# A change to a kernel

A Trainium2 kernel in raw Bass. Each change is traced through the code before it is run; then its result is given, and at the end why.

## The inputs

From the reference program:

~~~python
D_MODEL = 1024
BATCH = 1
SEQ = 1024
DEPTH = 1
DEC_BATCH = 8
DEC_SEQ = 8
PAST_LEN = 4096
PAGE_SIZE = 128
N_META = 16
N_HEADS = 8
QK_NOPE = 64
QK_ROPE = 32
QK_HEAD = QK_NOPE + QK_ROPE
V_HEAD = D_MODEL // N_HEADS
Q_LORA = 3 * D_MODEL // 8
KV_LORA = D_MODEL // 4
POOL_WIDTH = D_MODEL // 2
POOL_WINDOWS = (2, 4, 8, 16)
POOL_GROUPS = len(POOL_WINDOWS)
POOL_GROUP_WIDTH = POOL_WIDTH // POOL_GROUPS
POOL_GROUP_OUT = D_MODEL // POOL_GROUPS
POOL_STATE = max(POOL_WINDOWS) - 1
D_FF = 4 * D_MODEL
ROPE_BASE = 10000.0
EPS = 1e-6
Q_BLOCK = 128
SCALE = QK_HEAD ** -0.5
IN_WIDTHS = (POOL_WIDTH, Q_LORA, KV_LORA, QK_ROPE, 2 * D_MODEL)
D_IN = sum(IN_WIDTHS)
IN_SPLITS = tuple(int(s) for s in np.cumsum(IN_WIDTHS)[:-1])
kernel_name = "hybrid_pool_mla_decoder_step"
_drawn_inputs = setup_inputs
def setup_inputs(seed: int = 0) -> dict:
    key = jax.random.key(seed)
    ks = jax.random.split(key, 26)
    n_pages = PAST_LEN // PAGE_SIZE
    n_used = DEC_BATCH * n_pages
    n_phys = n_used + n_used // 4
    f32 = jnp.float32
    def nrm(k, shape, scale):
        return jax.random.normal(k, shape, f32) * scale
    def gain(k, n):
        return 1.0 + 0.1 * jax.random.normal(k, (n,), f32)
    page_table = jax.random.permutation(ks[5], n_phys)[:n_used].reshape(DEC_BATCH, n_pages).astype(jnp.int32)
    return {
        "x_prompt": nrm(ks[0], (BATCH, SEQ, D_MODEL), 1.0),
        "x_sample": nrm(ks[1], (DEC_BATCH, DEC_SEQ, D_MODEL), 1.0),
        "cache_kv_latent": nrm(ks[2], (n_phys, PAGE_SIZE, KV_LORA), 1.0),
        "cache_k_rope": nrm(ks[3], (n_phys, PAGE_SIZE, QK_ROPE), 1.0),
        "state_pool": nrm(ks[4], (DEC_BATCH, POOL_STATE, POOL_WIDTH), 1.0),
        "page_table": page_table,
        "meta_tokens": nrm(ks[6], (N_META, D_MODEL), 1.0),
        "g_attn": gain(ks[7], D_MODEL),
        "w_in": nrm(ks[8], (D_MODEL, D_IN), D_MODEL ** -0.5),
        "g_q_lat": gain(ks[9], Q_LORA),
        "w_uq": nrm(ks[10], (Q_LORA, N_HEADS * QK_HEAD), Q_LORA ** -0.5),
        "g_kv_lat": gain(ks[11], KV_LORA),
        "g_qn_nope": gain(ks[12], QK_NOPE),
        "g_qn_rope": gain(ks[13], QK_ROPE // 2),
        "w_uk": nrm(ks[14], (KV_LORA, N_HEADS, QK_NOPE), KV_LORA ** -0.5),
        "g_kn_nope": gain(ks[15], QK_NOPE),
        "g_kn_rope": gain(ks[16], QK_ROPE // 2),
        "w_uv": nrm(ks[17], (KV_LORA, N_HEADS, V_HEAD), KV_LORA ** -0.5),
        "w_pool_map": nrm(ks[18], (POOL_GROUPS, POOL_GROUP_WIDTH, POOL_GROUP_OUT), POOL_GROUP_WIDTH ** -0.5),
        "pool_scale": gain(ks[19], D_MODEL),
        "w_o": nrm(ks[20], (D_MODEL, D_MODEL), D_MODEL ** -0.5),
        "g_mlp": gain(ks[21], D_MODEL),
        "w_ff1": nrm(ks[22], (D_MODEL, D_FF), D_MODEL ** -0.5),
        "w_ff2": nrm(ks[23], (D_FF, D_MODEL), D_FF ** -0.5),
    }
def setup_inputs(seed=0):
    import zlib
    import numpy as np
    out = dict(_drawn_inputs(seed))
    spreads = {}
    factors = {'cache_kv_latent': 4.093,
     'cache_k_rope': 7.526,
     'g_q_lat': 8.0,
     'g_qn_nope': 8.0,
     'g_qn_rope': 8.0,
     'g_kn_nope': 8.0,
     'g_kn_rope': 8.0}
    for name, (base, spread) in spreads.items():
        noise = np.random.default_rng([zlib.crc32(name.encode()), seed]).standard_normal(out[name].shape)
        drawn = base * np.exp(spread * noise) if base else spread * noise
        out[name] = __import__('jax').numpy.asarray(drawn.astype(out[name].dtype))
    for name, factor in factors.items():
        out[name] = (out[name] * factor).astype(out[name].dtype)
    return out
~~~

## The kernel

This version passes the check below. Parts that the changes do not touch are left out, as marked.

~~~python
from contextlib import ExitStack
import numpy as np
import concourse.bass as bass
from concourse import mybir
from concourse.alu_op_type import AluOpType as ALU
ACT = mybir.ActivationFunctionType
F32 = mybir.dt.float32
F32R = mybir.dt.float32r
I32 = mybir.dt.int32
AX = mybir.AxisListType
RMAX = bass.bass_isa.ReduceOp.max
P = 128
D = 1024
KD = D // P
SEQ = 1024
# ... lines 16 to 19 left out
TS = NSEQ * NNEW
# ... lines 21 to 29 left out
FF = 4096
# ... lines 31 to 41 left out
EPS = 1e-6
NEG = -1e30
TOK = SEQ + TS
TOKM = TOK + META
FB = 256
# ... lines 47 to 57 left out
def allocator(nc, ctx):
    def sb(name, shape, dt=F32):
        return ctx.enter_context(nc.sbuf_tensor(name, list(shape), dt))
    def sem(name):
        return nc.alloc_semaphore(name)
    return sb, sem
def stage_allocator(nc, ctx):
    ctx.enter_context(nc.cleanup_on_exit())
    return allocator(nc, ctx)
def row(ap):
    return ap.rearrange("(a n) -> a n", a=1)
def col(ap):
    return ap.rearrange("(n a) -> n a", a=1)
def three_pass(nc, out, lh, ll, rh, rl, first, last):
    nc.tensor.matmul(out, lh, rh, start=first, stop=False)
    nc.tensor.matmul(out, lh, rl, start=False, stop=False)
    return nc.tensor.matmul(out, ll, rh, start=False, stop=last)
def f32(ap):
    return ap.bitcast(F32)
def load_constants(nc, A, C):
    with ExitStack() as ctx:
        sb, sem = stage_allocator(nc, ctx)
# ... lines 80 to 82 left out
        block = ctx.enter_context(nc.Block())
# ... lines 84 to 98 left out
        def _(pool):
            nc.gpsimd.memset(C["ident"][:], 0.0).then_inc(zeroed, 1)
            pool.wait_ge(zeroed, 1)
            nc.gpsimd.affine_select(out=C["ident"][:], in_=C["ident"][:], compare_op=ALU.not_equal, fill=1.0,
                                    base=0, pattern=[[-1, P]], channel_multiplier=1)
        @block.vector
        def _(dve):
            dve.wait_ge(const_in, 16 * 15)
            nc.vector.tensor_tensor(C["gqk"][:], gq[:, 0:1], gq[:, 1:2], ALU.mult)
            nc.vector.tensor_tensor(C["gqk_rope"][:], C["gr"][:, 0:1], C["gr"][:, 1:2], ALU.mult)
def front(nc, A, C, ps, tag, tiles, wlh, wll, w_uq, w_uk, cT, qT, kT, qk, ckr, WR):
    N = len(tiles)
    NP = min(2, N)
    with ExitStack() as ctx:
        sb, sem = stage_allocator(nc, ctx)
        n = lambda s: f"{tag}_{s}"
        x = sb(n("x"), [P, NP, D])
        xn = sb(n("xn"), [P, D])
        junk = sb(n("junk"), [P, D])
# ... lines 118 to 125 left out
        st = sb(n("st"), [P, N, 96])
        wraw = sb(n("wraw"), [P, WR, LAT])
        x_in = [sem(n(f"x_in{i}")) for i in range(2)]
        w_in = [sem(n(f"w_in{i}")) for i in range(WR)]
# ... lines 130 to 136 left out
        block = ctx.enter_context(nc.Block())
# ... lines 138 to 146 left out
        def _(sp):
            for i, (src, r, *_rest) in enumerate(tiles):
                wait_past(sp, s["xnd"], i - 1)
                sp.dma_start(x[0:r, i % 2, :], src).then_inc(x_in[i % 2], 16)
                if i == 0:
                    for k in range(KD):
                        wait_past(sp, wl_done, k - WR + 1)
                        sp.dma_start(wraw[:, k % WR, :], w_lat[:, k, :]).then_inc(w_in[k % WR], 16)
                    sp.dma_start(w_uq[:], A["w_uq"].rearrange("(k p) n -> p k n", p=P)).then_inc(uq_in, 16)
                    sp.dma_start(w_uk[:], A["w_uk"].rearrange("(k p) h d -> p k (h d)", p=P)).then_inc(uq_in, 16)
        @block.gpsimd
        def _(pool):
            for i, (_s, r, _t, _c, _q, c_out, kr_out) in enumerate(tiles):
                pool.wait_ge(s["ropek"], i + 1)
                pool.dma_start(c_out, ckr[0:r, i % 2, 0:KV]).then_inc(out_done[i % 2], 16)
                pool.dma_start(kr_out, ckr[0:r, i % 2, KV:KV + ROPE]).then_inc(out_done[i % 2], 16)
            for j in range(2):
                if N > j:
                    pool.wait_ge(out_done[j], 32 * ((N - j + 1) // 2))
# ... lines 166 to 421 left out
        sb, sem = stage_allocator(nc, ctx)
# ... lines 423 to 432 left out
        block = ctx.enter_context(nc.Block())
        qt_view = lambda s, rc: B["qt"][:, :, rc, s, :].rearrange("p b (h q) -> p b h q", h=H)
        @block.gpsimd
        def _(pool):
            nc.gpsimd.memset(mask[:], 0.0).then_inc(zeroed, 1)
            nc.gpsimd.memset(f32(B["qrz"][:]), 0.0).then_inc(zeroed, 1)
            pool.wait_ge(zeroed, 2)
            nc.gpsimd.affine_select(out=mask[:], in_=mask[:], compare_op=ALU.is_ge, fill=NEG, base=0,
                                    pattern=[[0, H], [1, NNEW]], channel_multiplier=-1).then_inc(masked, 1)
# ... lines 442 to 520 left out
def sample_attention(nc, A, C, ps, B):
    HQ = H * NNEW
    with ExitStack() as ctx:
        sb, sem = stage_allocator(nc, ctx)
# ... lines 525 to 533 left out
        ss = sb("ss", [P, 2, GP * H])
        var = sb("var", [P, 2, GP * H])
        sd = sb("sd", [P, 2, GP * H])
# ... lines 537 to 546 left out
        low = sb("low", [P, 2, GP * HQ])
        group_in = [sem(f"group_in{k}") for k in range(RING)]
        S = {k: sem("sa_" + k) for k in (
            "transposed", "hi", "lo", "kn", "sq", "ssq", "scored", "low", "summed", "krsq", "krss", "krv", "var", "sd", "rinv",
            "scaled", "newcopied", "lmax", "gmax", "shifted", "exp", "prob_hi",
            "prob_lo", "const", "c_hi", "c_lo", "ctx", "ctx_copied", "folded", "rden", "ctxn")}
        block = ctx.enter_context(nc.Block())
# ... lines 554 to 557 left out
            def load(k, lap, g):
                for j in range(GP):
                    page = nc.sync.value_load(C["pages"][0:1, bass.ds(g * GP + j, 1)], min_val=0, max_val=n_phys - 1)
                    sp.dma_start(c_ring[:, k, j, :], cache[bass.ds(page, 1), :, :].rearrange("a p n -> p (a n)")
                                 ).then_inc(group_in[k], 16)
                    sp.dma_start(kr_ring[:, k, j, :], krope[bass.ds(page, 1), :, :].rearrange("a p n -> p (a n)")
                                 ).then_inc(group_in[k], 16)
# ... lines 565 to 570 left out
        def steps(emit):
            def program(eng):
                if emit is pe_step:
                    eng.wait_ge(S["const"], 3)
                for g in range(RING):
                    emit(eng, g, g, 0, lambda x, g=g: 0 <= g - x, True)
                with eng.Fori(1, NG // RING) as lap:
                    for k in range(RING):
                        emit(eng, k, lap * RING + k, lap, lambda x: True, True)
                for g in range(NG, NG + LAG + 1):
                    emit(eng, g % RING, g, g // RING, lambda x, g=g: g - x < NG, False)
            return program
# ... lines 583 to 596 left out
                def high(j):
                    return nc.tensor.matmul(ps[:, 7, 0:KV + 2], prob_hl[:, gi * GP + j].rearrange("p s n -> p (s n)"),
                                            ch[:, kc % 2, j, :], start=gi == 0 and j == 0, stop=gi == GS - 1 and j == GP - 1)
                def low(j):
                    nc.tensor.matmul(ps[0:HQ, 7, 0:KV + 2], prob_hl[:, gi * GP + j, 0, :], cl[:, kc % 2, j, :],
                                     start=False, stop=False)
# ... lines 603 to 615 left out
                        nc.tensor.transpose(ps[:, rc, j * P:(j + 1) * P], c_ring[:, k, j, rc * P:(rc + 1) * P], C["ident"][:])
# ... lines 617 to 796 left out
        def _(dve):
            for j, (t, a, b, value) in enumerate(((ch, KV, KV + 1, 1.0), (ch, KV + 1, KV + 2, 0.0), (cl, KV, KV + 2, 0.0))):
                nc.vector.memset(f32(t[:, :, :, a:b]), value).then_inc(S["const"], 1)
            steps(dve_step)(dve)
# ... lines 801 to 803 left out
        sb, sem = stage_allocator(nc, ctx)
        ctxT = sb("ctxT", [P, 2, NSEQ, H, NNEW])
        uv_in, tp, tc, op = sem("sv_uv"), sem("sv_tp"), sem("sv_tc"), sem("sv_op")
        block = ctx.enter_context(nc.Block())
        @block.sync
        def _(sp):
            sp.dma_start(w_uv[:], A["w_uv"].rearrange("(k p) h d -> p k (h d)", p=P)).then_inc(uv_in, 16)
# ... lines 811 to 825 left out
        def _(dve):
            for rc in range(2):
                dve.wait_ge(tp, rc + 1)
                nc.vector.tensor_copy(ctxT[:, rc].rearrange("p b h q -> p (b h q)"), ps[:, rc, :]).then_inc(tc, 1)
            dve.wait_ge(op, 1)
            nc.vector.tensor_copy(oT8[:].rearrange("p h n -> p (h n)"), ps[:, 2, :])
# ... lines 832 to 856 left out
    side_in, side = {}, []
# ... lines 858 to 871 left out
        sb, sem = stage_allocator(nc, ctx)
# ... lines 873 to 886 left out
        w_in, row_in = sem("pa_w_in"), sem("pa_row_in")
        S = {k: sem("pa_" + k) for k in ("late0", "late", "const", "c_hi", "c_lo", "w_hi", "w_lo", "qk_hi", "k_lo", "q_lo",
                                         "side", "side_read", "v_hi", "top", "ntop", "row_hi", "row_lo",
                                         "scores", "exp", "p_hi", "p_lo", "pv", "rden", "out")}
        block = ctx.enter_context(nc.Block())
# ... lines 892 to 899 left out
        def _(pool):
            nc.gpsimd.memset(late[:], 0.0).then_inc(S["late0"], 1)
            pool.wait_ge(S["late0"], 1)
            nc.gpsimd.affine_select(out=late[:], in_=late[:], compare_op=ALU.is_ge, fill=NEG, base=0,
                                    pattern=[[1, P]], channel_multiplier=-1).then_inc(S["late"], 1)
            for h in range(H):
                src, hi, lo = sources(h)[0]
                pool.wait_ge(S["qk_hi"], 2 * h + 1)
                nc.gpsimd.tensor_tensor(lo[0:QK, h % 2, :], src, f32(hi[0:QK, h % 2, :]),
                                        ALU.subtract).then_inc(S["q_lo"], 1)
        @block.sync
        def _(sp):
            for rc in range(2):
                if rc:
                    sp.wait_ge(S["w_lo"], rc)
                sp.dma_start(w_raw, A["w_uv"].rearrange("(k p) h d -> p k (h d)", p=P)[:, rc, :]).then_inc(w_in, 16)
            for h in range(H):
                sp.wait_ge(S["row_lo"], h + 1)
                sp.dma_start(f32(qh[QK:QK + 1, h % 2, :]), f32(ntop_h[:])).then_inc(row_in, 16)
                sp.dma_start(f32(ql[QK:QK + 1, h % 2, :]), f32(ntop_l[:])).then_inc(row_in, 16)
# ... lines 920 to 957 left out
            nc.vector.tensor_copy(ident_r[:], C["ident"][:]).then_inc(S["const"], 1)
# ... lines 959 to 1059 left out
                        last = nc.tensor.transpose(ps[0:SEQ // P, n % 2, 0:P], ntop[:], C["ident"][:])
# ... lines 1061 to 1089 left out
def norm_transpose(nc, C, ps, tag, tiles, gain, load_gain, dst_h, dst_l, ahead):
    N = len(tiles)
    with ExitStack() as ctx:
        sb, sem = stage_allocator(nc, ctx)
        ring = sb(tag + "_x", [P, 4, D]) if tiles[0][1] is None else None
        xn = sb(tag + "_xn", [P, 2, D])
        junk = sb(tag + "_junk", [P, D])
        st = sb(tag + "_st", [P, N, 4])
        x_in = [sem(f"{tag}_in{i}") for i in range(4)]
        g_in, ahead_in = sem(tag + "_g"), sem(tag + "_ahead")
        S = {k: sem(f"{tag}_{k}") for k in ("ss", "var", "sd", "r", "xn", "tp", "hi", "lo")}
        block = ctx.enter_context(nc.Block())
# ... lines 1102 to 1106 left out
        src = lambda i: ring[:, i % 4, :] if ring is not None else tiles[i][1]
# ... lines 1108 to 1120 left out
        def _(act):
            for i in range(-1, N + 1):
                if i + 1 < N:
# ... lines 1124 to 1128 left out
                    nc.scalar.activation(junk[0:r, :], src(i + 1)[0:r, :], ACT.Square,
                                         accum_out=st[0:r, i + 1, 0:1]).then_inc(S["ss"], 1)
# ... lines 1131 to 1134 left out
                if i >= 1:
                    j = i - 1
                    r, c0 = tiles[j][2:]
# ... lines 1138 to 1143 left out
        def _(dve):
            if load_gain is not None:
                dve.wait_ge(g_in, 16)
            for i in range(-1, N + 1):
# ... lines 1148 to 1161 left out
                if i >= 1:
                    j = i - 1
                    r, c0 = tiles[j][2:]
# ... lines 1165 to 1187 left out
def merge_pieces(A, sb):
    M = {"raw": sb("m_raw", [P, 2, KD, P]), "wpm": sb("wpm", [P, 4, 256]), "pscale": sb("pscale", [P, 8]),
         "prev": sb("prev", [NSEQ * STATE, POOL])}
    w_all = A["w_in"].rearrange("(k p) n -> p k n", p=P)
    first = [(M["raw"][:, c], w_all[:, :, at:at + P]) for c, at in enumerate(merge_chunks()[:2])]
# ... lines 1193 to 1196 left out
def merge(nc, A, C, ps, xh, xl, oT, y, M):
    NB = 3
    groups_m = [(368 * i, 368 * (i + 1)) for i in range(3)]
    groups = [(0, 368), (368, 736), (736, TOK)]
    with ExitStack() as ctx:
        sb, sem = stage_allocator(nc, ctx)
        raw, wpm, pscale, prev = M["raw"], M["wpm"], M["pscale"], M["prev"]
        wh = sb("m_wh", [P, 2, KD, P], F32R)
        wl = sb("m_wl", [P, 2, KD, P], F32R)
# ... lines 1206 to 1211 left out
        tail = sb("tail", [P, 2, POOL])
        w_in = [sem(f"m_w{i}") for i in range(2)]
        S = {k: sem("m_" + k) for k in ("wh", "wl", "proj", "up", "uc", "prevp", "prevc", "pool_d", "chain", "sig",
                                        "poolp", "gp", "ga", "out", "tailp", "tailc", "tailo")}
        block = ctx.enter_context(nc.Block())
# ... lines 1217 to 1220 left out
        def _(sp):
            for c in range(2, NCH):
                sp.wait_ge(S["wl"], c - 1)
                sp.dma_start(raw[:, c % 2], w_all[:, :, cols[c]:cols[c] + P]).then_inc(w_in[c % 2], 16)
            sp.dma_start(y["state_s"][:, 0:STATE - NNEW, :], A["state_pool"][:, NNEW:STATE, :]).then_inc(S["tailo"], 16)
            sp.wait_ge(S["tailc"], 2)
            sp.dma_start(y["state_p"][0], tail[0:STATE, 0, :]).then_inc(S["tailo"], 16)
            for b in range(NSEQ):
                sp.dma_start(y["state_s"][b, STATE - NNEW:STATE, :], tail[NNEW * b:NNEW * (b + 1), 1, :]).then_inc(S["tailo"], 16)
            sp.wait_ge(S["tailo"], 16 * (2 + NSEQ))
# ... lines 1231 to 1264 left out
                        last = nc.tensor.transpose(ps[0:STATE, 6, g * P:(g + 1) * P], uP[:, g, TP - STATE:TP], C["ident"][:])
# ... lines 1266 to 1278 left out
        def _(act):
# ... lines 1280 to 1286 left out
            nc.scalar.activation(uS[:, :, :, 0:STATE],
                                 ps[:, 6, 0:480].rearrange("p (g b s) -> p g b s", g=4, b=NSEQ), ACT.Copy).then_inc(S["prevc"], 1)
            split(1)
            for c in range(NCH):
                b0 = NB * (c % 2)
                act.wait_ge(S["proj"], c + 1)
                if c < 4:
# ... lines 1294 to 1299 left out
                    nc.scalar.activation(uP[:, c, 0:META], ps[:, b0 + 2, TOK - 736:TOKM - 736], ACT.Copy).then_inc(S["uc"], 1)
# ... lines 1301 to 1312 left out
        def _(dve):
# ... lines 1314 to 1318 left out
            def split(c):
                dve.wait_ge(S["wh"], c + 1)
                nc.vector.tensor_tensor(wl[:, c % 2], raw[:, c % 2], f32(wh[:, c % 2]), ALU.subtract).then_inc(S["wl"], 1)
            def window(u, t, lo, out, g, shape):
                src, w, n = u, 1, shape
                cut = (lambda ap, a, b: ap[:, a:b]) if len(u.shape) == 2 else (lambda ap, a, b: ap[:, :, a:b])
                for s in range(g + 1):
                    dst = t[s % 2]
                    link(nc.vector.tensor_tensor(cut(dst, 2 * w - 1, n), cut(src, 2 * w - 1, n), cut(src, w - 1, n - w),
                                                 ALU.add))
                    src, w = dst, 2 * w
                nc.vector.scalar_tensor_tensor(out=out, in0=cut(src, lo, n), scalar=1.0 / w, in1=cut(u, lo, n),
                                               op0=ALU.mult, op1=ALU.subtract).then_inc(S["pool_d"], 1)
# ... lines 1332 to 1342 left out
            for k in range(2):
                dve.wait_ge(S["tailp"], k + 1)
                r = (STATE, TS)[k]
                nc.vector.tensor_copy(tail[0:r, k, :], ps[0:r, 6 + k, :]).then_inc(S["tailc"], 1)
            for j in range(KD):
                if 6 + 2 * j < NCH:
                    split(6 + 2 * j)
                for b, (lo, hi) in enumerate(groups):
                    i = 3 * j + b
                    dve.wait_ge(S["sig"], 2 * j + 1)
                    dve.wait_ge(S["poolp"], i + 1)
                    nc.vector.scalar_tensor_tensor(out=gate[:, 0, lo:hi], in0=ps[:, 6 + i % 2, 0:hi - lo],
                                                   scalar=pscale[:, j:j + 1], in1=gate[:, 0, lo:hi],
                                                   op0=ALU.mult, op1=ALU.mult).then_inc(S["gp"], 1)
                dve.wait_ge(S["sig"], 2 * j + 2)
                nc.vector.tensor_tensor(oT[:, j, :], oT[:, j, :], gate[:, 1, :], ALU.mult).then_inc(S["ga"], 1)
                dve.wait_ge(S["ga"], 2 * j + 1)
                dve.wait_ge(S["gp"], 3 * j + 3)
# ... lines 1361 to 1509 stand in the diff
                pe.wait_ge(S["w2l"], fb + 1)
                pe.wait_ge(S["zl"], 2 * t - 4)
                for i, (tile, half) in enumerate(pieces[n]):
# ... lines 1513 to 1518 stand in the diff
                            last = three_pass(nc, ps[:, bank, :], zh[:, par, a, tc:tc + P], zl[:, par, a, tc:tc + P],
                                              w2h[:, a, out], w2l[:, a, out], a == 0, a == 1)
                    else:
                        both = [zh[:, par, a, tc:tc + 2 * TS] for a in range(2)]
                        nc.tensor.matmul(ps[:, bank, :], both[0], w2h[:, 0, out], start=True, stop=False)
                        for a in range(2):
# ... lines 1525 to 1545 stand in the diff
                for a in range(2):
                    act.wait_ge(S["p1"], 2 * t + (a - 3))
# ... lines 1548 to 1571 stand in the diff
                        nc.vector.tensor_tensor(zh[:, par, a, w:w + TS], z[:, a, w - TS:w], f32(zh[:, par, a, w - TS:w]),
                                                ALU.subtract).then_inc(S["side"], 1)
                        w = w - TS
                        dve.wait_ge(S["side"], side_count(lap, k, a))
                    nc.vector.tensor_tensor(zl[:, par, a, 0:w], z[:, a, 0:w], f32(zh[:, par, a, 0:w]),
                                            ALU.subtract).then_inc(S["zl"], 1)
                    w = width[n]
            if valid(3):
                n = (k - 3) % NGR
                for i, (tile, half) in enumerate(pieces[n]):
                    bank = 4 + (6 * ((k - 3) % LAP) + i) % 4
# ... lines 1583 to 1596 stand in the diff
        ps = whole.enter_context(nc.psum_tensor("ps", [P, 8, 512], F32))
        C = {
            "ident": sb("ident", [P, P]), "rope": sb("rope", [P, INNER_ROPE_TILES * 64]),
            "g_attn": sb("g_attn_b", [P, D]), "g_ql": sb("g_ql_b", [P, QL]), "g_kv": sb("g_kv_b", [P, KV]),
            "gqk": sb("gqk", [QK, 1]), "gr": sb("gr", [ROPE, 2]), "gqk_rope": sb("gqk_rope", [ROPE, 1]),
            "pages": sb("pages", [1, NSEQ * NPAGE], I32),
        }
        load_constants(nc, A, C)
        oT8 = sb("oT8", [P, H, TS])
        xs = A["x_sample"].rearrange("b q n -> (b q) n")
        with ExitStack() as ctx:
            sb, _sem = allocator(nc, ctx)
# ... lines 1609 to 1614 left out
            with ExitStack() as inner:
                sbi, _sem = allocator(nc, inner)
# ... lines 1617 to 1620 left out
                with ExitStack() as weights:
                    sbw, _sem = allocator(nc, weights)
# ... lines 1623 to 1628 left out
            with nc.sbuf_tensor("s_w_uv", [P, 2, D], F32) as w_uv:
                sample_values(nc, A, C, ps, B, w_uv, oT8)
        with ExitStack() as rest:
            sb, _sem = allocator(nc, rest)
            oT = sb("oT", [P, H, TOK])
            xp = A["x_prompt"].rearrange("b (t p) n -> (b t) p n", p=P)
            with ExitStack() as ctx:
                sb, _sem = allocator(nc, ctx)
                cT = sb("p_cT", [P, 2, TP])
                qT, kT = oT, sb("p_kT", [QK, H, TP])
                with ExitStack() as inner:
                    sbi, _sem = allocator(nc, inner)
# ... lines 1641 to 1649 left out
            with nc.Block() as block:
                @block.vector
                def _(dve):
                    nc.vector.tensor_copy(oT[:, :, SEQ:TOK], oT8[:])
            with ExitStack() as ctx:
                sb, _sem = allocator(nc, ctx)
                xh, xl = sb("xh", [P, KD, TOKM], F32R), sb("xl", [P, KD, TOKM], F32R)
                tiles = [([(0, P, xp[t])], None, P, P * t) for t in range(8)]
                tiles.append(([(0, TS, xs), (TS, TS + META, A["meta_tokens"])], None, TS + META, SEQ))
# ... lines 1659 to 1678 stand in the diff
_OUTS = [("y_p", (1, SEQ, D)), ("y_s", (NSEQ, NNEW, D)), ("c_p", (1, TP, KV)), ("kr_p", (1, TP, ROPE)),
         ("state_p", (1, STATE, POOL)), ("c_s", (TS, KV)), ("kr_s", (TS, ROPE)), ("state_s", (NSEQ, STATE, POOL))]
def kernel(**inputs):
    import concourse.bacc as bacc
    from concourse.bass_utils import run_bass_kernel_spmd
    nc = bacc.Bacc("TRN2", target_bir_lowering=False, num_devices=1)
    arrays, A, y = {}, {}, {}
    for name in _INS:
        a = np.ascontiguousarray(inputs[name])
        arrays["in_" + name] = a
        A[name] = nc.dram_tensor("in_" + name, a.shape, mybir.dt.from_np(a.dtype), kind="ExternalInput").ap()
    table = rope_table()
    arrays["rope_table"] = table
    A["rope_table"] = nc.dram_tensor("rope_table", table.shape, F32, kind="ExternalInput").ap()
# ... lines 1693 to 1700 left out
~~~

## The check

Each version is built for the chip and then run in the instruction-level simulator with its race detector on. The run must end, and the outputs must be finite and agree with the reference within bounds. A version can fail by a data race, a semaphore race, a deadlock, NaN or inf, wrong values, a read of memory that it has not written, or a refusal by the build. The simulator fills memory that was never written with NaN and refuses most reads of bytes that still belong to an earlier tile.

## Change 1, to the kernel above

~~~diff
--- before.py
+++ after.py
@@ -1361,149 +1361,149 @@
                 nc.vector.tensor_tensor(oT[:, j, :], oT[:, j, :], gate[:, 0, :], ALU.add).then_inc(S["ga"], 1)
                 if 7 + 2 * j < NCH:
                     split(7 + 2 * j)
-def output_projection(nc, A, ps, m, h, x_into_h):
+def tail(nc, A, C, ps, m, x_tiles, results):
+    NF = FF // FB
+    NGR = 3
+    LAP = 2 * NGR
+    NS = NF * NGR
+    NT = 9
+    groups = [(0, (0, 1, 2)), (384, (3, 4, 5)), (768, (6, 7, 8))]
+    width = [384, 384, TOK - 768]
+    pieces = [[(t, hf) for t in g for hf in range(2)] for _c, g in groups]
     tiles = [(t, P) for t in range(8)] + [(8, TS)]
     with ExitStack() as ctx:
         sb, sem = stage_allocator(nc, ctx)
         mh = sb("mh", [P, KD, TOK], F32R)
         ml = sb("ml", [P, KD, TOK], F32R)
-        raw = sb("o_raw", [P, 4, 512])
-        wh = sb("o_wh", [P, 2, KD, 512], F32R)
-        wl = sb("o_wl", [P, 2, KD, 512], F32R)
-        w_in = [sem(f"o_w{i}") for i in range(4)]
-        x_in = sem("o_x")
-        S = {k: sem("o_" + k) for k in ("mh", "ml", "wh", "wl", "p", "h")}
+        w1h = sb("f_w1h", [P, 2, KD, FB], F32R)
+        w1l = sb("f_w1l", [P, 2, KD, FB], F32R)
+        late_h = sb("f_late_h", [P, KD * 512], F32R)
+        late_l = sb("f_late_l", [P, KD * 512], F32R)
+        raw1 = sb("f_raw1", [P, KD, FB])
+        raw2 = sb("f_raw2", [P, 2, D])
+        h8 = sb("h8", [P, D])
+        xn0 = sb("f_xn", [P, D])
+        st = sb("f_st", [P, NT, 4])
+        o_raw = raw1[:].rearrange("p k f -> p (k f)").rearrange("p (a n) -> p a n", a=4)
+        woh = [w1h[:].rearrange("p a k f -> p (a k f)").rearrange("p (k n) -> p k n", k=KD),
+               late_h[:].rearrange("p (k n) -> p k n", k=KD)]
+        wol = [w1l[:].rearrange("p a k f -> p (a k f)").rearrange("p (k n) -> p k n", k=KD),
+               late_l[:].rearrange("p (k n) -> p k n", k=KD)]
+        w2h = late_h[:, 0:2 * D].rearrange("p (a n) -> p a n", a=2)
+        w2l = late_l[:, 0:2 * D].rearrange("p (a n) -> p a n", a=2)
+        zh = late_h[:, 2 * D:2 * D + 4 * 384].rearrange("p (b a n) -> p b a n", b=2, a=2)
+        zl = late_l[:, 2 * D:2 * D + 4 * 384].rearrange("p (b a n) -> p b a n", b=2, a=2)
+        z = sb("f_z", [P, 2, 384])
+        junk = raw2[:, 0, :]
+        xn = [xn0[:], raw2[:, 1, :]]
+        halves = raw1[0:TS].rearrange("p k f -> p (k f)")[:, 0:D]
+        h07 = m[:].rearrange("p h n -> p (h n)")[:, 0:8 * D].rearrange("p (t n) -> p t n", n=D)
+        h = [h07[:, t, :] for t in range(8)] + [h8[:]]
+        gain = C["g_attn"]
+        in_o = [sem(f"o_w{i}") for i in range(4)]
+        x_in = [sem(f"o_x{i}") for i in range(2)]
+        g_in = sem("o_gain")
+        in1, in2, stored = sem("f_in1"), sem("f_in2"), sem("f_stored")
+        folded_in, folded = sem("f_folded_in"), sem("f_folded")
+        S = {k: sem("f_" + k) for k in ("mh", "ml", "woh", "wol", "p", "h", "h8z", "ss", "var", "sd", "r", "xn", "tp", "hi",
+                                        "lo", "w1h", "w1l", "w2h", "w2l", "p1", "relu", "z", "zh", "side", "zl", "p2", "y")}
         block = ctx.enter_context(nc.Block())
         w_o = A["w_o"].rearrange("(k p) n -> p k n", p=P)
+        w1 = A["w_ff1"].rearrange("(k p) f -> p k f", p=P)
+        w2 = A["w_ff2"].rearrange("(c p) n -> p c n", p=P)
         @block.sync
         def _(sp):
-            for half in range(2):
-                for k in range(KD):
-                    i = KD * half + k
-                    if i >= 4:
-                        sp.wait_ge(S["wl"], i - 3)
-                    sp.dma_start(raw[:, i % 4, :], w_o[:, k, 512 * half:512 * half + 512]).then_inc(w_in[i % 4], 16)
+            for i in range(2 * KD):
+                half, k = i // KD, i % KD
+                if i >= 4:
+                    sp.wait_ge(S["wol"], i - 3)
+                sp.dma_start(o_raw[:, i % 4, :], w_o[:, k, 512 * half:512 * half + 512]).then_inc(in_o[i % 4], 16)
+                if i == 4:
+                    sp.dma_start(gain[:], row(A["g_mlp"]).broadcast_to([P, D])).then_inc(g_in, 16)
+            sp.wait_ge(S["wol"], 2 * KD)
+            sp.dma_start(raw1[:], w1[:, :, 0:FB]).then_inc(in1, 16)
+            sp.wait_ge(S["ss"], NT)
+            sp.wait_ge(S["tp"], 2 * (NT - 1))
+            sp.dma_start(raw2[:], w2[:, 0:2, :]).then_inc(in2, 16)
+            with sp.Fori(1, NF) as fb:
+                sp.wait_ge(S["w1l"], fb)
+                sp.dma_start(raw1[:], w1[:, :, bass.ds(fb * FB, FB)]).then_inc(in1, 16)
+                sp.wait_ge(S["w2l"], fb)
+                sp.dma_start(raw2[:], w2[:, bass.ds(fb * 2, 2), :]).then_inc(in2, 16)
+            for n, (dst, t0, t1) in enumerate(results[:NGR]):
+                sp.wait_ge(S["y"], 6 * (NS - NGR) + 6 * (n + 1))
+                if n == NGR - 1:
+                    sp.wait_ge(S["w1l"], NF)
+                    sp.dma_start(halves, h8[TS:2 * TS, :]).then_inc(folded_in, 16)
+                sp.dma_start(dst, h07[:, t0:t1, :]).then_inc(stored, 16)
+            sp.wait_ge(folded, 1)
+            sp.dma_start(results[NGR][0], h8[0:TS, :]).then_inc(stored, 16)
+            sp.wait_ge(stored, 16 * len(results))
         @block.gpsimd
         def _(pool):
-            nc.gpsimd.memset(h[8][TS:P, :], 0.0)
-            pool.wait_ge(S["ml"], KD)
-            for dst, src in x_into_h:
-                pool.dma_start(dst, src).then_inc(x_in, 16)
-        @block.scalar
-        def _(act):
-            for half in range(2):
-                for k in range(KD):
-                    i = KD * half + k
-                    if not half:
-                        nc.scalar.activation(mh[:, k, :], m[:, k, :], ACT.Copy).then_inc(S["mh"], 1)
-                    act.wait_ge(w_in[i % 4], 16 * (i // 4 + 1))
-                    nc.scalar.activation(wh[:, half, k, :], raw[:, i % 4, :], ACT.Copy).then_inc(S["wh"], 1)
-        @block.vector
-        def _(dve):
-            for half in range(2):
-                for k in range(KD):
-                    i = KD * half + k
-                    if not half:
-                        dve.wait_ge(S["mh"], k + 1)
-                        nc.vector.tensor_tensor(ml[:, k, :], m[:, k, :], f32(mh[:, k, :]), ALU.subtract).then_inc(S["ml"], 1)
-                    dve.wait_ge(S["wh"], i + 1)
-                    nc.vector.tensor_tensor(wl[:, half, k, :], raw[:, i % 4, :], f32(wh[:, half, k, :]),
-                                            ALU.subtract).then_inc(S["wl"], 1)
-            dve.wait_ge(x_in, 16 * 2)
-            for half in range(2):
-                for i, (t, r) in enumerate(tiles):
-                    n = 9 * half + i
-                    dve.wait_ge(S["p"], n + 1)
-                    part = h[t][0:r, 512 * half:512 * half + 512]
-                    nc.vector.tensor_tensor(part, part, ps[0:r, n % 8, :], ALU.add).then_inc(S["h"], 1)
-        @block.tensor
-        def _(pe):
-            for half in range(2):
-                for i, (t, r) in enumerate(tiles):
-                    n = 9 * half + i
-                    if n >= 8:
-                        pe.wait_ge(S["h"], n - 7)
-                    for k in range(KD):
-                        if i == 0:
-                            pe.wait_ge(S["wl"], KD * half + k + 1)
-                            if not half:
-                                pe.wait_ge(S["ml"], k + 1)
-                        last = three_pass(nc, ps[0:r, n % 8, :], mh[:, k, P * t:P * t + r], ml[:, k, P * t:P * t + r],
-                                          wh[:, half, k, :], wl[:, half, k, :], k == 0, k == KD - 1)
-                    last.then_inc(S["p"], 1)
-def mlp_pieces(nc, A, sb):
-    raw = sb("f_raw1", [P, KD, FB]), sb("f_raw2", [P, 2, D])
-    w1 = A["w_ff1"].rearrange("(k p) f -> p k f", p=P)
-    w2 = A["w_ff2"].rearrange("(c p) n -> p c n", p=P)
-    return raw, [(raw[0][:], w1[:, :, 0:FB]), (raw[1][:], w2[:, 0:2, :])]
-def mlp(nc, A, ps, xh, xl, h, raw, results):
-    NF = FF // FB
-    NGR = 3
-    LAP = 2 * NGR
-    groups = [(0, (0, 1, 2)), (384, (3, 4, 5)), (768, (6, 7, 8))]
-    width = [384, 384, TOK - 768]
-    pieces = [[(t, hf) for t in g for hf in range(2)] for _c, g in groups]
-    with ExitStack() as ctx:
-        sb, sem = stage_allocator(nc, ctx)
-        raw1, raw2 = raw
-        w1h = sb("f_w1h", [P, 2, KD, FB], F32R)
-        w1l = sb("f_w1l", [P, 2, KD, FB], F32R)
-        w2h = sb("f_w2h", [P, 2, D], F32R)
-        w2l = sb("f_w2l", [P, 2, D], F32R)
-        z = sb("f_z", [P, 2, 384])
-        zh = sb("f_zh", [P, 2, 2, 384], F32R)
-        zl = sb("f_zl", [P, 2, 2, 384], F32R)
-        in1, in2, stored = sem("f_in1"), sem("f_in2"), sem("f_stored")
-        halves = sb("f_halves", [TS, D])
-        folded_in, folded = sem("f_folded_in"), sem("f_folded")
-        S = {k: sem("f_" + k) for k in ("w1h", "w1l", "w2h", "w2l", "p1", "relu", "z", "zh", "side", "zl", "p2", "y")}
-        block = ctx.enter_context(nc.Block())
-        w1 = A["w_ff1"].rearrange("(k p) f -> p k f", p=P)
-        w2 = A["w_ff2"].rearrange("(c p) n -> p c n", p=P)
-        NS = NF * NGR
-        @block.sync
-        def _(sp):
-            def load(fb):
-                sp.dma_start(raw1[:], w1[:, :, bass.ds(fb * FB, FB)]).then_inc(in1, 16)
-                return sp.dma_start(raw2[:], w2[:, bass.ds(fb * 2, 2), :])
-            with sp.Fori(1, NF) as fb:
-                sp.wait_ge(S["w1l"], fb)
-                sp.wait_ge(S["w2l"], fb)
-                load(fb).then_inc(in2, 16)
-            for n, (dst, src) in enumerate(results[:NGR]):
-                sp.wait_ge(S["y"], 6 * (NS - NGR) + 6 * (n + 1))
-                if n == NGR - 1:
-                    sp.dma_start(halves[:], h[8][TS:2 * TS, :]).then_inc(folded_in, 16)
-                sp.dma_start(dst, src).then_inc(stored, 16)
-            sp.wait_ge(folded, 1)
-            sp.dma_start(*results[NGR]).then_inc(stored, 16)
-            sp.wait_ge(stored, 16 * len(results))
-        def steps(emit):
-            def program(eng):
-                for t in range(LAP):
-                    emit(eng, t, t, 0, lambda x, t=t: 0 <= t - x, True)
-                with eng.Fori(1, NS // LAP) as lap:
-                    for k in range(LAP):
-                        emit(eng, k, lap * LAP + k, lap, lambda x: True, True)
-                for t in range(NS, NS + 3):
-                    emit(eng, t % LAP, t, t // LAP, lambda x, t=t: t - x < NS, False)
-            return program
+            nc.gpsimd.memset(h8[TS:P, :], 0.0).then_inc(S["h8z"], 1)
+            pool.dma_start(h8[0:TS, :], x_tiles[8]).then_inc(x_in[0], 16)
+            for t in range(8):
+                pool.wait_ge(S["ml"], t + 1)
+                pool.dma_start(h[t], x_tiles[t]).then_inc(x_in[t % 2], 16)
+        def steps(emit, eng):
+            for t in range(LAP):
+                emit(eng, t, t, 0, lambda x, t=t: 0 <= t - x, True)
+            with eng.Fori(1, NS // LAP) as lap:
+                for k in range(LAP):
+                    emit(eng, k, lap * LAP + k, lap, lambda x: True, True)
+            for t in range(NS, NS + 3):
+                emit(eng, t % LAP, t, t // LAP, lambda x, t=t: t - x < NS, False)
         def side_count(lap, k, a):
             return 4 * lap + (2 * ((k - 2) // NGR) + a + 1)
+        def square(t):
+            r = tiles[t][1]
+            nc.scalar.wait_ge(S["h"], NT + t + 1)
+            nc.scalar.activation(junk[0:r, :], h[t][0:r, :], ACT.Square, accum_out=st[0:r, t, 0:1]).then_inc(S["ss"], 1)
+            nc.scalar.wait_ge(S["var"], t + 1)
+            nc.scalar.activation(st[0:r, t, 2:3], st[0:r, t, 1:2], ACT.Sqrt).then_inc(S["sd"], 1)
+        def turned(t, half):
+            bank = 6 if t == NT - 1 else 2 * (t % 2)
+            return ps[:, bank + half, :].rearrange("p (a b) -> p a b", b=P)[:, :, 0:tiles[t][1]]
+        def columns(x, t, half):
+            return x[:, 4 * half:4 * half + 4, P * t:P * t + tiles[t][1]]
+        def high(t):
+            for half in range(2):
+                nc.scalar.wait_ge(S["tp"], 2 * t + half + 1)
+                nc.scalar.activation(columns(mh, t, half), turned(t, half), ACT.Copy).then_inc(S["hi"], 1)
+        def low(t):
+            for half in range(2):
+                nc.vector.wait_ge(S["hi"], 2 * t + half + 1)
+                nc.vector.tensor_tensor(columns(ml, t, half), turned(t, half), f32(columns(mh, t, half)),
+                                        ALU.subtract).then_inc(S["lo"], 1)
+        def transpose_tile(pe, t):
+            r = tiles[t][1]
+            pe.wait_ge(S["xn"], t + 1)
+            if 2 <= t < NT - 1:
+                pe.wait_ge(S["lo"], 2 * (t - 1))
+            for k in range(KD):
+                last = nc.tensor.transpose(turned(t, k // 4)[:, k % 4, :], xn[t % 2][0:r, k * P:(k + 1) * P],
+                                           C["ident"][0:r, 0:r])
+                if k % 4 == 3:
+                    last.then_inc(S["tp"], 1)
         def pe_step(pe, k, t, lap, valid, more):
             if valid(2):
                 n, par, wp = (k - 2) % NGR, k % 2, ((k - 2) % LAP) // NGR
                 fb = lap * 2 + (k - 2) // NGR
                 pe.wait_ge(S["w1l"], fb + 1)
+                if not valid(5):
+                    pe.wait_ge(S["lo"], (14, 16, 18)[n])
                 c0, w = groups[n][0], width[n]
                 for a in range(2):
                     if valid(4):
                         pe.wait_ge(S["relu"], 2 * t + (a - 7))
                     for kk in range(KD):
                         last = three_pass(nc, ps[:, 2 * par + a, 0:w], w1h[:, wp, kk, a * P:(a + 1) * P],
-                                          w1l[:, wp, kk, a * P:(a + 1) * P], xh[:, kk, c0:c0 + w], xl[:, kk, c0:c0 + w],
+                                          w1l[:, wp, kk, a * P:(a + 1) * P], mh[:, kk, c0:c0 + w], ml[:, kk, c0:c0 + w],
                                           kk == 0, kk == KD - 1)
                     last.then_inc(S["p1"], 1)
+                    if not valid(3) and a == 0:
+                        transpose_tile(pe, NT - 1)
             if valid(3):
                 n, par, wp = (k - 3) % NGR, (k + 1) % 2, ((k - 3) % LAP) // NGR
                 fb = lap * 2 + (k - 3) // NGR
@@ -1513,6 +1513,10 @@
                     bank = 4 + (6 * ((k - 3) % LAP) + i) % 4
                     if valid(4) or i >= 4:
                         pe.wait_ge(S["y"], 6 * t + (i - 21))
+                    elif i == 0:
+                        pe.wait_ge(S["h"], 2 * NT)
+                    elif i == 2:
+                        pe.wait_ge(S["lo"], 2 * NT)
                     tc, out = (tile % NGR) * P, slice(512 * half, 512 * half + 512)
                     if tile < 8:
                         for a in range(2):
@@ -1525,21 +1529,21 @@
                             nc.tensor.matmul(ps[0:TS, bank, :], both[a][:, 0:TS], w2l[:, a, out], start=False, stop=False)
                         last = nc.tensor.matmul(ps[:, bank, :], both[1], w2h[:, 1, out], start=False, stop=True)
                     last.then_inc(S["p2"], 1)
+        def w1_high(act, k, fb):
+            act.wait_ge(in1, 16 * (fb + 1))
+            nc.scalar.activation(w1h[:, k // NGR], raw1[:], ACT.Copy).then_inc(S["w1h"], 1)
         def act_step(act, k, t, lap, valid, more):
             if k % NGR == 0 and valid(3):
                 fb = lap * 2 + (k // NGR - 1)
-                if valid(6):
-                    act.wait_ge(in2, 16 * fb)
+                act.wait_ge(in2, 16 * (fb + 1))
                 if valid(6):
                     act.wait_ge(S["p2"], 18 * fb)
-                nc.scalar.activation(w2h[:], raw2[:], ACT.Copy).then_inc(S["w2h"], 1)
-            if more and k % NGR == 1:
+                nc.scalar.activation(w2h, raw2[:], ACT.Copy).then_inc(S["w2h"], 1)
+            if more and k % NGR == 1 and valid(2):
                 fb = lap * 2 + k // NGR
-                if valid(2):
-                    act.wait_ge(in1, 16 * fb)
                 if valid(6):
                     act.wait_ge(S["p1"], 6 * fb - 6)
-                nc.scalar.activation(w1h[:, k // NGR], raw1[:], ACT.Copy).then_inc(S["w1h"], 1)
+                w1_high(act, k, fb)
             if valid(2):
                 n, par = (k - 2) % NGR, k % 2
                 w = width[n]
@@ -1548,24 +1552,30 @@
                     if valid(3):
                         act.wait_ge(S["zl"], 2 * t + (a - 5))
                     nc.scalar.activation(z[:, a, 0:w], ps[:, 2 * par + a, 0:w], ACT.Relu).then_inc(S["relu"], 1)
+                    if not valid(3) and a == 0:
+                        high(NT - 1)
                 for a in range(2):
                     act.wait_ge(S["z"], 2 * t + (a - 3))
                     if valid(4):
                         act.wait_ge(S["p2"], 6 * t - 18)
                     nc.scalar.activation(zh[:, par, a, 0:w], z[:, a, 0:w], ACT.Copy).then_inc(S["zh"], 1)
+        def w1_low(dve, k, fb):
+            dve.wait_ge(S["w1h"], fb + 1)
+            nc.vector.tensor_tensor(w1l[:, k // NGR], raw1[:], f32(w1h[:, k // NGR]), ALU.subtract).then_inc(S["w1l"], 1)
         def dve_step(dve, k, t, lap, valid, more):
             if k % NGR == 0 and valid(3):
                 dve.wait_ge(S["w2h"], lap * 2 + k // NGR)
-                nc.vector.tensor_tensor(w2l[:], raw2[:], f32(w2h[:]), ALU.subtract).then_inc(S["w2l"], 1)
-            if more and k % NGR == 1:
-                dve.wait_ge(S["w1h"], lap * 2 + (k // NGR + 1))
-                nc.vector.tensor_tensor(w1l[:, k // NGR], raw1[:], f32(w1h[:, k // NGR]), ALU.subtract).then_inc(S["w1l"], 1)
+                nc.vector.tensor_tensor(w2l, raw2[:], f32(w2h), ALU.subtract).then_inc(S["w2l"], 1)
+            if more and k % NGR == 1 and valid(2):
+                w1_low(dve, k, lap * 2 + k // NGR)
             if valid(2):
                 n, par = (k - 2) % NGR, k % 2
                 w = width[n]
                 for a in range(2):
                     dve.wait_ge(S["relu"], 2 * t + (a - 3))
                     nc.vector.tensor_tensor(z[:, a, 0:w], z[:, a, 0:w], z[:, a, 0:w], ALU.mult).then_inc(S["z"], 1)
+                    if not valid(3) and a == 0:
+                        low(NT - 1)
                 for a in range(2):
                     dve.wait_ge(S["zh"], 2 * t + (a - 3))
                     if n == NGR - 1:
@@ -1583,14 +1593,85 @@
                     part = h[tile][:, 512 * half:512 * half + 512]
                     dve.wait_ge(S["p2"], 6 * t + (i - 17))
                     nc.vector.tensor_tensor(part, part, ps[:, bank, :], ALU.add).then_inc(S["y"], 1)
-        block.tensor(steps(pe_step))
-        block.scalar(steps(act_step))
+        @block.tensor
+        def _(pe):
+            for n in range(2 * NT):
+                half, i = n // NT, n % NT
+                t, r = tiles[i]
+                bank = 4 + n % 4 if half else n % 8
+                if half:
+                    pe.wait_ge(S["h"], n - 3)
+                elif n >= 8:
+                    pe.wait_ge(S["h"], n - 7)
+                for k in range(KD):
+                    if i == 0:
+                        pe.wait_ge(S["wol"], KD * half + k + 1)
+                        if not half:
+                            pe.wait_ge(S["ml"], k + 1)
+                    last = three_pass(nc, ps[0:r, bank, :], mh[:, k, P * t:P * t + r], ml[:, k, P * t:P * t + r],
+                                      woh[half][:, k, :], wol[half][:, k, :], k == 0, k == KD - 1)
+                last.then_inc(S["p"], 1)
+                if half and i >= 1:
+                    transpose_tile(pe, i - 1)
+            steps(pe_step, pe)
+        @block.scalar
+        def _(act):
+            for i in range(2 * KD):
+                half, k = i // KD, i % KD
+                if not half:
+                    nc.scalar.activation(mh[:, k, :], m[:, k, :], ACT.Copy).then_inc(S["mh"], 1)
+                act.wait_ge(in_o[i % 4], 16 * (i // 4 + 1))
+                nc.scalar.activation(woh[half][:, k, :], o_raw[:, i % 4, :], ACT.Copy).then_inc(S["woh"], 1)
+            for t in range(NT):
+                square(t)
+                if t >= 1:
+                    high(t - 1)
+                if t == 3:
+                    w1_high(act, 1, 0)
+            act.wait_ge(S["p"], 2 * NT)
+            steps(act_step, act)
         @block.vector
         def _(dve):
-            steps(dve_step)(dve)
+            def add(n):
+                half, (t, r) = n // NT, tiles[n % NT]
+                bank = 4 + n % 4 if half else n % 8
+                dve.wait_ge(S["p"], n + 1)
+                part = h[t][0:r, 512 * half:512 * half + 512]
+                nc.vector.tensor_tensor(part, part, ps[0:r, bank, :], ALU.add).then_inc(S["h"], 1)
+            for k in range(KD):
+                dve.wait_ge(S["mh"], k + 1)
+                nc.vector.tensor_tensor(ml[:, k, :], m[:, k, :], f32(mh[:, k, :]), ALU.subtract).then_inc(S["ml"], 1)
+                dve.wait_ge(S["woh"], k + 1)
+                nc.vector.tensor_tensor(wol[0][:, k, :], o_raw[:, k % 4, :], f32(woh[0][:, k, :]), ALU.subtract).then_inc(S["wol"], 1)
+            for n in range(NT):
+                if n < KD:
+                    i = KD + n
+                    dve.wait_ge(S["woh"], i + 1)
+                    nc.vector.tensor_tensor(wol[1][:, n, :], o_raw[:, i % 4, :], f32(woh[1][:, n, :]), ALU.subtract).then_inc(S["wol"], 1)
+                dve.wait_ge(x_in[n % 2], 16 * (n // 2 + 1 + (n % 2 == 0 and n < 8)))
+                add(n)
+            dve.wait_ge(g_in, 16)
+            dve.wait_ge(S["h8z"], 1)
+            for t in range(NT):
+                r = tiles[t][1]
+                add(NT + t)
+                dve.wait_ge(S["ss"], t + 1)
+                nc.vector.tensor_scalar(st[0:r, t, 1:2], st[0:r, t, 0:1], 1.0 / D, EPS, ALU.mult, ALU.add).then_inc(S["var"], 1)
+                dve.wait_ge(S["sd"], t + 1)
+                nc.vector.reciprocal(st[0:r, t, 3:4], st[0:r, t, 2:3]).then_inc(S["r"], 1)
+                dve.wait_ge(S["r"], t + 1)
+                if t >= 2:
+                    dve.wait_ge(S["tp"], 2 * (t - 1))
+                nc.vector.scalar_tensor_tensor(out=xn[t % 2][0:r, :], in0=h[t][0:r, :], scalar=st[0:r, t, 3:4],
+                                               in1=gain[0:r, :], op0=ALU.mult, op1=ALU.mult).then_inc(S["xn"], 1)
+                if t >= 1:
+                    low(t - 1)
+                if t == 3:
+                    w1_low(dve, 1, 0)
+            steps(dve_step, dve)
             dve.wait_ge(folded_in, 16)
             dve.wait_ge(S["y"], 6 * NS)
-            nc.vector.tensor_tensor(h[8][0:TS, :], h[8][0:TS, :], halves[:], ALU.add).then_inc(folded, 1)
+            nc.vector.tensor_tensor(h8[0:TS, :], h8[0:TS, :], halves, ALU.add).then_inc(folded, 1)
 def program(nc, A, y):
     with ExitStack() as whole:
         sb, _sem = allocator(nc, whole)
@@ -1659,20 +1740,10 @@
                 M, first = merge_pieces(A, sb)
                 norm_transpose(nc, C, ps, "nx", tiles, C["g_attn"], None, xh, xl, first)
                 merge(nc, A, C, ps, xh, xl, oT, y, M)
-            with ExitStack() as ctx:
-                sb, _sem = allocator(nc, ctx)
-                h07 = oT[:].rearrange("p h n -> p (h n)")[:, 0:8 * D].rearrange("p (t n) -> p t n", n=D)
-                h8 = sb("h8", [P, D])
-                h = [h07[:, t, :] for t in range(8)] + [h8[:]]
-                output_projection(nc, A, ps, oT, h, [(h07, A["x_prompt"].rearrange("b (t p) n -> p (b t) n", p=P)),
-                                                     (h8[0:TS, :], xs)])
-                hh, hl = sb("hh", [P, KD, TOK], F32R), sb("hl", [P, KD, TOK], F32R)
-                tiles = [(None, h[t], P, P * t) for t in range(8)] + [(None, h[8], TS, SEQ)]
-                raw, first = mlp_pieces(nc, A, sb)
-                norm_transpose(nc, C, ps, "nh", tiles, C["g_attn"], A["g_mlp"], hh, hl, first)
-                y_p = y["y_p"].rearrange("b (t p) n -> p (b t) n", p=P)
-                mlp(nc, A, ps, hh, hl, h, raw, [(y_p[:, 0:3, :], h07[:, 0:3, :]), (y_p[:, 3:6, :], h07[:, 3:6, :]),
-                                           (y_p[:, 6:8, :], h07[:, 6:8, :]), (y["y_s"].rearrange("b q n -> (b q) n"), h8[0:TS, :])])
+            y_p = y["y_p"].rearrange("b (t p) n -> p (b t) n", p=P)
+            tail(nc, A, C, ps, oT, [xp[t] for t in range(8)] + [xs],
+                 [(y_p[:, 0:3, :], 0, 3), (y_p[:, 3:6, :], 3, 6), (y_p[:, 6:8, :], 6, 8),
+                  (y["y_s"].rearrange("b q n -> (b q) n"),)])
 _INS = ["x_prompt", "x_sample", "cache_kv_latent", "cache_k_rope", "state_pool", "page_table", "meta_tokens", "g_attn",
         "w_in", "g_q_lat", "w_uq", "g_kv_lat", "g_qn_nope", "g_qn_rope", "w_uk", "g_kn_nope", "g_kn_rope", "w_uv",
         "w_pool_map", "pool_scale", "w_o", "g_mlp", "w_ff1", "w_ff2"]
~~~

### Trace

1. The diff, in order.
   - `output_projection`, `mlp_pieces` and `mlp` merge into `tail`. Buffers: `mh`, `ml`, `w1h/w1l`, `late_h/late_l`, `raw1`, `raw2`, `h8`, `f_xn`, `st`, `z`. `woh/wol`, `w2h/w2l`, `zh/zl`, `junk`, `xn[1]`, `halves` and `h07` are views.
   - Sync: `o_raw` on four semaphores, gain, `raw1`, `raw2`, the loop, results.
   - Pool: `h8` memset and nine loads of x on two `x_in` semaphores.
   - PE, ACT, DVE: projection banks `n % 8`, then `4 + n % 4`; transposes in banks 0-3, tile 8 in 6-7; `w1_high/w1_low` hoisted; new `lo`, `h`, `in1`, `in2` waits.
   - `program` calls `tail`.

2. Space, bytes per partition. `mh`+`ml` 69632, `w1h`+`w1l` 32768, `late_*` 32768, `raw1` 8192, `raw2` 8192, `h8` 4096, `f_xn` 4096, `st` 144, `z` 3072: 162960. `oT` adds 34816, giving 197776. Constants without `rope`: 512+4096+1536+1024+16+1024 = 8208, and `oT8` 2048: 208032. The usable space is about 208 KiB (about 212,800), so about 4,800 remain. `rope` takes 256 per tile. `INNER_ROPE_TILES` is not printed; up to 18 tiles fit, and ten would cover all 1104 token rows. No refusal is shown.

3. Can x overwrite `m` while it is being read? `h[t]` holds floats 1024t..1024t+1023, and `m[:, k]` starts at 1088k. The highest k touched is t (t=7: 8191 // 1088 = 7). `pool.wait_ge(S["ml"], t + 1)` follows both the ACT and the DVE reads of k ≤ t. Closed.

4. Which increments meet the DVE wait on `x_in`? Pool sends tile 8 and tiles 0, 2, 4, 6 to `x_in[0]`, and tiles 1, 3, 5, 7 to `x_in[1]`. The final totals are 80 and 64. The wait is `16 * (n // 2 + 1 + (n % 2 == 0 and n < 8))`: n=0 32, n=1 16, n=2 48, n=3 32, n=8 80. The totals suit issue order.
   Is tile 2 held until the wait for 32 has passed? Its only gate is `S["ml"] >= 3`. DVE produces all eight `ml` increments in its first loop, before the wait at n=0. So tiles 8, 0, 2, 4 and 6 can all be in flight on `x_in[0]` when DVE waits for 32, and tiles 1, 3, 5, 7 on `x_in[1]` when it waits for 16.
   The Trainium skill's DMA page states that a DMA's 16 increments come from engines that finish independently, that completion is not FIFO per issuer, and that two DMAs in flight on one semaphore can satisfy a threshold before the earlier one has landed. Some engines' +1 for tile 2 can replace missing ones for tile 0. Then `add(0)` reads `h[0]` with part of tile 0 still to land. No other line orders that DMA with `add(0)`: `S["p"] >= 1` concerns only PE. This stays open as a finding.

5. Is another semaphore shared this way? `in_o[i % 4]` is reissued only after `wol >= i - 3`, so one is in flight. `in1` is reissued after `w1l >= fb`, `in2` after `w2l >= fb`. `stored` and `tailo` are awaited at their totals. These are closed; only `x_in` lacks such a gate.

6. Projection banks. n=8 uses bank 0 after `h >= 1`. n=9: bank 5, `h >= 6` covers n=5. n=12: bank 4, `h >= 9` covers n=4. n=13: bank 5, `h >= 10` covers n=9. n=17: bank 5, `h >= 14` covers n=13. Transpose 0 takes banks 0-1 after `xn >= 1`, which follows `add(8)`, the last reader of bank 0. Transposes 2 to 7 also wait `lo >= 2 * (t - 1)`, covering tile t-2. Clean.

7. Does `high(t)` overwrite `mh` that PE still needs? Transpose t is issued after projection n = 10+t, and the last reader of tile t is n = 9+t. PE matmuls complete in order, so `tp` implies the read is over. Tile 8 is turned after n=17. Closed by that order.

8. Deadlock around the transposes. After n=10, PE waits `xn >= 1`. DVE needs `add(9)` (p=10), `ss` and `sd`; ACT `square(0)` needs h=10. All are available. At t=1, `low(0)` needs `hi`, which ACT gives after `square(1)`, whose h=11 comes from `add(10)` with p=11, incremented before transpose 0. At t=3, `w1_high` needs `in1`, issued after wol=16. At t=8, DVE needs tp=14, reached after n=16. No cycle.

9. Aliases. `w1h[:, 0]` is written by ACT after `square(3)`, h=13, so p=13 and half 0 is finished with `woh[0]`. `late_h` is reused after `act.wait_ge(S["p"], 2 * NT)`; DVE's `w2l` and `zl` follow `w2h` and `zh`. `raw2` is loaded after `ss >= 9` (junk) and `tp >= 16` (odd tiles of `xn[1]`). `xn[0]` for tile 8 waits tp=14, tile 6. `raw1` as `halves` waits `w1l >= NF`. All ordered.

10. Pipeline start. At t=2 PE needs lo=14 (banks 0-1, tile 6), at t=3 lo=16 (tile 7), at t=4 lo=18 (tile 8's columns). Tile 8 is transposed after a=0 into banks 6-7; ACT `high(8)` follows relu a=0 and DVE `low(8)` follows z a=0, so a=1 can advance. At t=3, piece 0 uses bank 4 after h=18, piece 2 uses bank 6 after lo=18, piece 4 waits y=1.

11. Middle and end. NF=16, NS=48, eight laps. Lap 1, k=1: fb=2, `in1 >= 48`, `p1 >= 6`. At t=48: fb=15, `in2 >= 256`, exactly the total. `more` is false there, so no extra w1. The skipped w1 at t=1 is the hoisted one. The last results wait y=288. Counts agree.

12. Operands: each DVE operation takes at most one PSUM tensor; Pool touches only SBUF; transposes write fp32 columns within one bank. `h8[TS:P]` is zeroed before use through `h8z`.

13. The rest of the restructuring closes. The `x_in` waits are the one fault found: several ungated DMAs can meet a partial threshold. A race detector should meet it at the first waits in the residual add, as a semaphore race, before any value comparison. The uncertainty is whether the simulator treats same-queue DMA completions as ordered.

Verdict before the run: it fails with a semaphore race (chance of passing: 33 in 100).

### Result

The version failed with a semaphore race.

~~~text
SemaphoreRace: DVE (I-18981) waits for semaphore $104 o_x0 >= 32, which can be met by Pool (I-16691) (incremented it to 16), Pool (I-16693) (incremented it to 32) and also by Pool (I-16701) (incremented it to 64), Pool (I-16705) (incremented it to 80): on hardware the wait may pass after either.
~~~

## Trying a fix

Step 4 found this. `o_x0` is `x_in[0]`; the wait for 32 is n=0's. By issue order, 16 and 32 belong to tiles 8 and 0, 64 and 80 to tiles 4 and 6. Each tile needs its own semaphore, which keeps the loads free to overlap.

~~~diff
--- before.py
+++ after.py
@@ -1402,5 +1402,5 @@
         gain = C["g_attn"]
         in_o = [sem(f"o_w{i}") for i in range(4)]
-        x_in = [sem(f"o_x{i}") for i in range(2)]
+        x_in = [sem(f"o_x{i}") for i in range(NT)]
         g_in = sem("o_gain")
         in1, in2, stored = sem("f_in1"), sem("f_in2"), sem("f_stored")
@@ -1443,8 +1443,8 @@
         def _(pool):
             nc.gpsimd.memset(h8[TS:P, :], 0.0).then_inc(S["h8z"], 1)
-            pool.dma_start(h8[0:TS, :], x_tiles[8]).then_inc(x_in[0], 16)
+            pool.dma_start(h8[0:TS, :], x_tiles[8]).then_inc(x_in[8], 16)
             for t in range(8):
                 pool.wait_ge(S["ml"], t + 1)
-                pool.dma_start(h[t], x_tiles[t]).then_inc(x_in[t % 2], 16)
+                pool.dma_start(h[t], x_tiles[t]).then_inc(x_in[t], 16)
         def steps(emit, eng):
             for t in range(LAP):
@@ -1649,5 +1649,5 @@
                     dve.wait_ge(S["woh"], i + 1)
                     nc.vector.tensor_tensor(wol[1][:, n, :], o_raw[:, i % 4, :], f32(woh[1][:, n, :]), ALU.subtract).then_inc(S["wol"], 1)
-                dve.wait_ge(x_in[n % 2], 16 * (n // 2 + 1 + (n % 2 == 0 and n < 8)))
+                dve.wait_ge(x_in[n], 16)
                 add(n)
             dve.wait_ge(g_in, 16)
~~~

Each of the nine semaphores gets one DMA's 16 increments, and `add(n)` waits for exactly its own tile, so no other load can meet the wait. Seven more semaphores are taken; with `o_x0` at 104 and about 34 allocated after it, the 256 should hold if numbers run upward. SBUF is unchanged. The remaining risk is a second fault in the restructured pipeline, which the race stopped the run from reaching; recounting its bank, `lo` and `h` waits shows none. Chance of passing: 85 in 100.

The patched version passed the check.

The run confirms that separate semaphores clear the race and that nothing else in the change trips the check; the patched version was not run on a chip. The patch cures the fault: nine counts for nine loads, each awaited at its full 16. It adds no wait and keeps every part of the change, giving up only seven more semaphores. "Each tile needs its own semaphore" is too strong: awaiting both totals, 80 and 64, before `add(0)` would also do, at the cost of overlap.

## Why change 1 failed

The deciding rule is in the Trainium skill's DMA page: a DMA's 16 increments come from engines that finish independently, so two DMAs in flight on one semaphore can fill an earlier threshold. A chip could therefore run `add(0)` on an `h[0]` that has only partly landed; not run. Before the change, `output_projection` also shared one semaphore between two loads, but waited for the full total, `16 * 2`.

The trace in hindsight. Step 4 decided it, and its counts hold. Its example is tile 2, whose increment leads to 48; the message names those to 64 and 80, of tiles 4 and 6, and the run does not show why it leaves out 48. Step 13 left open whether same-queue DMA completions count as ordered; the message settles that the checker does not take them so for the increments it names. Step 2 rested on the left-out `INNER_ROPE_TILES`. The patched version, which adds only semaphores and keeps all buffers, passes, so the space doubt and the closures of steps 3 and 5 to 12 met no objection from the check; that settles nothing about a chip.

To carry over. When several DMAs share a semaphore, check each wait below the total: every increment that it does not count must be ordered after the wait, or after the increments that it does count. Issue order alone gives neither.
